# A change to a kernel

A Trainium2 kernel in Tile for eight cores. Each change is traced through the code before it is run; then its result is given, and at the end why.

## The inputs

From the reference program:

~~~python
D_MODEL = 2048
BATCH = 1
SEQ = 256
DEPTH = 1
CHUNK = 64
MIX_WIDTH = D_MODEL
CONV_CH = MIX_WIDTH // 2
SSM_CH = MIX_WIDTH - CONV_CH
CONV_WIDTH = 31
SSM_GROUP_WIDTH = 16
SSM_GROUPS = SSM_CH // SSM_GROUP_WIDTH
SSM_STATE = 64
IN_COLS = 2 * CONV_CH + 2 * SSM_CH
N_GROUPS = 4
EXPERTS_PER_GROUP = 8
TOP_K = 2
D_EXPERT = 512
EPS = 1e-6
kernel_name = 'hymba_conformer_s5_hmoe_trunk'
~~~

The reference program's inputs, by name, type and shape, before any split over the cores:

~~~text
x: bfloat16 [1, 256, 2048]
c: bfloat16 [1, 2048]
w_ada: bfloat16 [1, 2048, 12288]
b_ada: bfloat16 [1, 12288]
norm1_g: bfloat16 [1, 2048]
w_in: bfloat16 [1, 2048, 4096]
conv_w: bfloat16 [1, 31, 1024]
conv_b: bfloat16 [1, 1024]
conv_ln_g: bfloat16 [1, 1024]
conv_ln_b: bfloat16 [1, 1024]
ssm_a_re: bfloat16 [1, 64, 64]
ssm_a_im: bfloat16 [1, 64, 64]
ssm_b_re: bfloat16 [1, 64, 64, 16]
ssm_b_im: bfloat16 [1, 64, 64, 16]
ssm_c_re: bfloat16 [1, 64, 16, 64]
ssm_c_im: bfloat16 [1, 64, 16, 64]
ssm_d: bfloat16 [1, 1024]
ssm_log_dt: bfloat16 [1, 64]
out_norm_conv_g: bfloat16 [1, 1024]
out_norm_ssm_g: bfloat16 [1, 1024]
w_out: bfloat16 [1, 2048, 2048]
norm2_g: bfloat16 [1, 2048]
router_group_w: bfloat16 [1, 2048, 4]
router_group_b: bfloat16 [1, 4]
router_expert_w: bfloat16 [1, 4, 2048, 8]
router_expert_b: bfloat16 [1, 4, 8]
exp_w_gate: bfloat16 [1, 4, 8, 2048, 512]
exp_w_up: bfloat16 [1, 4, 8, 2048, 512]
exp_w_down: bfloat16 [1, 4, 8, 512, 2048]
final_norm_g: bfloat16 [2048]
~~~

## The kernel

This version passes the check below. Parts that the changes do not touch are left out, as marked.

~~~python
import numpy as np
import ml_dtypes
import concourse.bass as bass
import concourse.tile as tile
from concourse import mybir
BF = mybir.dt.bfloat16
F32 = mybir.dt.float32
ALU = mybir.AluOpType
AF = mybir.ActivationFunctionType
AX = mybir.AxisListType
RG = [list(range(8))]
ALL8 = ("core_a", "core_b", "hbm")
EPS = 1e-6
MAGIC = 12582912.0
HOOK = None
def input_shard_spec():
    return {
        "conv_w": (None, None, ALL8),
        "conv_b": (None, ALL8),
        "conv_ln_g": (None, ALL8),
        "conv_ln_b": (None, ALL8),
        "ssm_a_re": (None, ALL8, None),
# ... lines 23 to 35 left out
def _const_table():
    q = np.arange(128)
    ident = np.eye(128)
    upper = (q[:, None] < q[None, :]).astype(np.float32)
    ones = np.ones((128, 128))
    same_i = (q[:, None] % 16 == q[None, :] % 16).astype(np.float32)
    gmask = ((q[:, None] // 64) == ((q[None, :] % 32) // 16)).astype(np.float32)
    iota = np.tile(np.arange(256)[None, :], (128, 1))
    e8 = np.zeros((128, 128))
# ... lines 45 to 48 left out
def kernel(tc, ins, outs):
    nc = tc.nc
    V, S, T, G, SP = nc.vector, nc.scalar, nc.tensor, nc.gpsimd, nc.sync
    pid = nc.partition_id()
    out = outs[0]
    def dump(name, ap):
        if HOOK is not None:
            HOOK(nc, name, ap)
    stream = []
    def wload(o, i, depth=3):
        d = SP.dma_start(out=o, in_=i)
        if len(stream) >= depth:
            tc.add_manual_dep(
                d.ins,
                stream[-depth].ins.name,
                mybir.DependencyInfo(mybir.DependencyClass.Sync, mybir.DependencyReason.DATA),
                reason="stream window",
            )
        stream.append(d)
        return d
    with (
        tc.tile_pool(name="big", bufs=1) as big,
        tc.tile_pool(name="mo", bufs=1) as mo,
        tc.tile_pool(name="mid", bufs=1) as mid,
        tc.tile_pool(name="ps", bufs=1, space=bass.MemoryType.PSUM) as pp,
    ):
        K1 = 1024
        where = {}
        def put(pool, base, items):
            off = base
            for nm, kb in items:
                where[nm] = (pool, int(off))
                off += int(kb * 1024)
            return off
# ... lines 83 to 85 left out
        for a, b in (("rnd", "pa"), ("junk", "pb"), ("diag", "pc"), ("q1", "pa"), ("q2", "pb"), ("q3", "pc"), ("q4", "pd"), ("bm0", "pd")):
            where[a] = where[b]
        put(mo, 0, [("wo", 8), ("Y", 16.25), ("XG", 8), ("LG", 2.5), ("dg", 8)])
        where["ypart"] = where["wo"]
        where["xg"] = where["dg"]
        put(mo, 8 * K1, [("sgm0", 2), ("sgm1", 2), ("hm0", 1), ("hm1", 1), ("hmT", 2), ("yE0", 2), ("yE1", 2), ("Sel", 1), ("SelW", 1), ("SWT", 1)])
        end = put(mo, 42.75 * K1, [("zp", 1.25), ("zz", 2), ("u", 1), ("gt", 1), ("sgt", 1), ("valB", 1), ("th", 1), ("yv", 1), ("gt2", 1), ("ys4", 1), ("yc2", 1), ("yhs", 1.125), ("yhc", 1.125), ("vr", 2)])
        end = max(end, put(mo, 42.75 * K1, [("xoT", 1), ("t1", 2), ("t2", 2), ("x1T", 2), ("x1gT", 2), ("sqx", 2), ("x1t", 2)]))
        end = max(end, put(mo, 42.75 * K1, [("ysl", 8), ("O", 8)]))
        end = put(mo, end, [("x1F", 2)])
        put(mo, 34.75 * K1, [("rB0", 1), ("rB1", 1), ("rg0", 2), ("rg1", 2), ("x1gb", 1), ("x1gt", 1)])
        where["x2"] = where["sgm0"]
        where["sq2"] = where["sgm1"]
        where["of"] = where["hm0"]
        def at(shape, dt, name):
            pool, off = where[name]
            return pool.tile(shape, dt, name=name, offset=off)
        def bank(i, shape, dt=F32, name=None):
            return pp.tile(shape, dt, tag=f"bank{i}", name=name or f"bank{i}")
        sched = tc.manual_schedule(engines={mybir.EngineType.PE, mybir.EngineType.DVE, mybir.EngineType.Activation, mybir.EngineType.Pool, mybir.EngineType.SP})
        sched.__enter__()
        ct = mid.tile([46, 128], BF, name="ct")
        SP.dma_start(out=ct[0:16, :], in_=ins["c"][0].rearrange("(k p) -> k p", p=128))
        cst_d = nc.inline_tensor(_const_table(), name="cst_table")
        cst = mid.tile([128, 6 * 128 + 256], BF, name="cst")
        SP.dma_start(out=cst[:], in_=cst_d[:, :])
        ident, upper, ones, same_i, gmask, e8 = [cst[:, 128 * i : 128 * (i + 1)] for i in range(6)]
        iota = cst[:, 768:1024]
        b6 = ins["b_ada"][0].rearrange("(m d) -> m d", m=6)
        ada6 = ins["w_ada"][0].rearrange("(k p) (m d) -> p k m d", p=128, m=6)
        def load_ada(m, kb):
            t = big.tile([128, 16, 256], BF, name=f"wada{m}", offset=int(kb * K1))
            for hh in range(2):
                wload(t[:, 8 * hh : 8 * hh + 8, :], ada6[:, 8 * hh : 8 * hh + 8, m, bass.ds(pid * 256, 256)])
            return t
        rta = mid.tile([8, 128], BF, name="rta")
        rt = mid.tile([37, 128], BF, name="rt")
        ldr = mid.tile([1, 8], BF, name="ldr")
        bts = mid.tile([128, 2, 4, 16], BF, name="bts")
        cts = mid.tile([128, 2, 2, 64], BF, name="cts")
        fr = mid.tile([72, 256], BF, name="fr")
        RWb = mid.tile([128, 2, 36], BF, name="RWb")
        brc = mid.tile([36, 1], BF, name="brc")
        xo = mid.tile([128, 2, 256], BF, name="xo")
        xt = big.tile([128, 2, 2048], BF, name="xt", offset=64 * K1)
# ... lines 131 to 156 left out
        ]
        def some_small(n):
            for o, i in small[:n]:
                SP.dma_start(out=o, in_=i)
            del small[:n]
# ... lines 162 to 167 left out
        win = big.tile([128, 16, 3, 128], BF, name="win", offset=0)
        win3 = big.tile([128, 16, 128], BF, name="win3", offset=64 * K1)
# ... lines 170 to 181 left out
        nhalf = mid.tile([128, 1], F32, name="nhalf")
        G.memset(nhalf[:], -0.5)
        def rsq(o, i):
            G.tensor_tensor(o, i, nhalf[:].to_broadcast([128, i.shape[-1]]), ALU.pow)
        identf = mid.tile([128, 128], F32, name="identf")
        V.tensor_copy(identf[:], ident)
        onesf = mid.tile([128, 128], F32, name="onesf")
        V.memset(onesf[:], 1.0)
        samef = mid.tile([128, 128], F32, name="samef")
        V.tensor_copy(samef[:], same_i)
        ev1 = mid.tile([128, 8, 4], F32, name="ev1")
        ev2 = mid.tile([128, 8, 4], F32, name="ev2")
        ev4 = mid.tile([128, 8, 5], F32, name="ev4")
        Yf = at([128, 2, 8, 258], F32, "Y")
        Y = [Yf[:, i].bitcast(BF) for i in range(2)]
        XG = at([128, 8, 512], BF, "XG")
        LG = at([128, 8, 74], F32, "LG")
        x1F = at([128, 2, 256], F32, "x1F")
        cctx = tc.collective(
            replica_groups=RG,
            shared_outs=[ev1[:], ev2[:], ev4[:], Yf[:], XG[:], LG[:], x1F[:]],
            sems=8,
        )
        cc = cctx.__enter__()
        def bcast(sem, pairs, acquire, **kw):
            inc = 0
            for o, i, pat in pairs:
                inc += cc.remote_dma_broadcast_einops(o, i, remote_sem=cc.sems[sem], repeat=pat, **kw)
            cc.wait_inc(cc.sems[sem], inc, acquire=acquire)
        psc = bank(7, [128, 16], BF, "psc")
        T.transpose(psc[:], ct[0:16, :], ident[0:16, 0:16])
        cT = mid.tile([128, 46], F32, name="cT")
        V.tensor_copy(cT[:, 0:16], psc[:])
        th16 = mid.tile([128, 16], F32, name="th16")
# ... lines 216 to 218 left out
        chl = mid.tile([128, 16, 2], BF, name="chl")
        V.tensor_copy(chl[:, :, 0], th16[:])
        V.tensor_sub(chl[:, :, 1], th16[:], chl[:, :, 0])
        def colmods(ps, m):
            for b in range(2):
                for k in range(16):
                    T.matmul(ps[:, b, :], wada[m][:, k, 128 * b : 128 * b + 128], chl[:, k, :], start=k == 0, stop=k == 15)
        mods = mid.tile([128, 6, 2], F32, name="mods")
        psq = bank(7, [128, 8], BF, "psq")
        T.transpose(psq[:], rta[:], ident[0:8, 0:8])
        pra = mid.tile([128, 8], F32, name="pra")
# ... lines 230 to 232 left out
        sm = mid.tile([128, 24, 4], F32, name="sm")
# ... lines 234 to 258 left out
        ssx = mid.tile([128, 2], F32, name="ssx")
# ... lines 260 to 270 left out
        xT = big.tile([128, 16, 256], BF, name="xT", offset=72 * K1)
# ... lines 272 to 278 left out
        S.activation(cosT, sinT, AF.Sin, scale=3.1415925)
        S.activation(sinT, sinT, AF.Sin, scale=6.283185)
        S.activation(cosT, cosT, AF.Square)
        warm = mid.tile([128, 1], F32, name="warm")
# ... lines 283 to 289 left out
        for m in range(2):
            colmods(psm[:, m], m)
        def keep_warm(n):
            wps = bank(7, [128, 512], F32, "wps")
            for _ in range(n):
                T.matmul(wps[:], ident, xT[:, 0:2, :].rearrange("p k t -> p (k t)"), start=True, stop=True)
# ... lines 296 to 311 left out
        bb = at([128, 3, 4, 16], F32, "bb")
        def fb(ap):
            return ap.unsqueeze(2).to_broadcast([128, 4, 16])
        G.tensor_tensor(bb[:, 0], bts[:, 0], fb(fre), ALU.mult)
# ... lines 316 to 322 left out
        rb = mid.tile([128, 256], F32, name="rb")
# ... lines 324 to 326 left out
        CT = mid.tile([128, 3, 128], F32, name="CT")
# ... lines 328 to 338 left out
        pr_ = mid.tile([128, 37], F32, name="pr_")
        V.tensor_copy(pr_[:], psrt[:])
        dg = at([128, 31, 128], BF, "dg")
        prh = mid.tile([128, 31], F32, name="prh")
# ... lines 343 to 345 left out
        gsc = mid.tile([128, 2], F32, name="gsc")
# ... lines 347 to 349 left out
        gs = mid.tile([128, 16], F32, name="gs")
# ... lines 351 to 353 left out
        hT = big.tile([128, 16, 2, 258], BF, name="hT", offset=80 * K1)
# ... lines 355 to 357 left out
        psp = [bank(i, [128, 257], F32, f"psp{i}") for i in range(4)]
        def pmm(f, k):
            for a in range(2):
                T.matmul(psp[f][:], (win3[:, k, :] if f == 3 else win[:, k, f, :]), hT[:, k, a, 0:257], start=k == 0 and a == 0, stop=k == 15 and a == 1)
# ... lines 362 to 366 left out
        bp = mid.tile([128, 4], F32, name="bp")
        gm4 = gmask.rearrange("p (b g h) -> p b g h", b=4, g=2)
        bm2 = [at([128, 4, 2, 16], F32, f"bm{i}") for i in range(2)]
        BT = at([128, 2, 128], F32, "BT")
# ... lines 371 to 377 left out
        for k in range(16, 31):
            S.activation(dg[:, k, :], ident, AF.Copy, scale=prh[:, k : k + 1])
        def pbias(f, scale=None):
            if scale is None:
                V.tensor_copy(bp[:, f : f + 1], psp[f][:, 256:257])
            else:
                V.tensor_scalar(bp[:, f : f + 1], psp[f][:, 256:257], scale, None, ALU.mult)
            return bp[:, f : f + 1]
        u = at([128, 256], F32, "u")
        V.tensor_tensor(u[:], psp[2][:, 0:256], rb[:], ALU.mult)
        V.tensor_scalar(u[:], u[:], pbias(2), None, ALU.add)
        dump("u", u[:])
        bu = [bank(4 + b, [128, 2, 256], F32, f"bu{b}") for b in range(4)]
        for i in range(2):
            for b in range(4):
                sl = slice(32 * b, 32 * b + 32)
                T.matmul(bu[b][:, i, :], BT[sl, i, :], u[sl, :], start=True, stop=True, tile_position=(32 * b, 0))
        for k in range(16):
            pmm(1, k)
        pa = at([128, 1024], F32, "pa")
        pb = at([128, 1024], F32, "pb")
        pc_ = at([128, 1024], F32, "pc")
        pd = at([128, 1024], F32, "pd")
        def prod(b):
            cl = slice(256 * b, 256 * b + 256)
            br, bi = bu[b][:, 0, :], bu[b][:, 1, :]
            V.tensor_tensor(pa[:, cl], cosT[:, cl], br, ALU.mult)
            V.tensor_tensor(pb[:, cl], sinT[:, cl], bi, ALU.mult)
            G.tensor_tensor(pa[:, cl], pa[:, cl], pb[:, cl], ALU.add)
            V.tensor_tensor(pc_[:, cl], cosT[:, cl], bi, ALU.mult)
            V.tensor_tensor(pd[:, cl], sinT[:, cl], br, ALU.mult)
            G.tensor_tensor(pc_[:, cl], pc_[:, cl], pd[:, cl], ALU.subtract)
        prod(0)
        valB = at([128, 256], F32, "valB")
        V.tensor_tensor(valB[:], psp[0][:, 0:256], rb[:], ALU.mult)
        V.tensor_scalar(valB[:], valB[:], pbias(0), None, ALU.add)
        prod(1)
        th = at([128, 256], F32, "th")
        V.tensor_tensor(th[:], psp[1][:, 0:256], rb[:], ALU.mult)
        S.activation(th[:], th[:], AF.Tanh, scale=0.5, bias=pbias(1, 0.5))
        V.scalar_tensor_tensor(valB[:], th[:], 1.0, valB[:], ALU.add, ALU.mult)
        V.tensor_copy(zp[:, 0, 30:286], valB[:])
        V.tensor_sub(zp[:, 1, 30:286], valB[:], zp[:, 0, 30:286])
        prod(2)
        prod(3)
        psm4 = bank(2, [128, 4, 2, 2], F32, "psm4")
        for m in range(3):
            colmods(psm4[:, m], 2 + m)
        psz = bank(0, [128, 256], F32, "psz")
        for k in range(31):
            for a in range(2):
# ... lines 429 to 431 left out
        zz = at([128, 2, 256], F32, "zz")
# ... lines 433 to 446 left out
        for i in range(2):
            for b in range(2):
                T.matmul(pss[:, 2 * i + b : 2 * i + b + 1], zz[:, i, 128 * b : 128 * b + 128], onesf[:, 0:1], start=True, stop=True)
        st1 = mid.tile([128, 4], F32, name="st1")
        S.copy(st1[:], pss[:])
        bcast(1, [(ev2[:], st1[:], "R p f -> S p R f")], [ev2[:]])
        psy = bank(4, [128, 256], F32, "psy")
        for n, (i, j) in enumerate(((0, 0), (1, 2), (2, 1), (3, 1))):
            for b in range(4):
                sl = slice(32 * b, 32 * b + 32)
                T.matmul(psy[sl, :], CT[:, j, sl], q[i][:, 256 * b : 256 * b + 256], start=n == 0, stop=n == 3, tile_position=(0, 32 * b))
        colmods(psm4[:, 3], 5)
        for k in range(4, 16):
            pmm(3, k)
        sgt = at([128, 256], F32, "sgt")
        V.tensor_tensor(sgt[:], psp[3][:, 0:256], rb[:], ALU.mult)
        S.activation(sgt[:], sgt[:], AF.Tanh, scale=0.5, bias=pbias(3, 0.5))
        def spread(ps, dgt, vals, n):
            V.tensor_tensor(dgt[:], identf[:].unsqueeze(1).to_broadcast([128, n, 128]), vals.unsqueeze(2).to_broadcast([128, n, 128]), ALU.mult)
            T.matmul(ps[:], onesf[:], dgt[:].rearrange("p a t -> p (a t)"), start=True, stop=True)
        ms = mid.tile([128, 4], F32, name="ms")
        msq = mid.tile([128, 2], F32, name="msq")
        V.tensor_reduce(out=ms[:], in_=ev2[:].rearrange("p r f -> p f r"), axis=AX.X, op=ALU.add)
        V.tensor_scalar(ms[:], ms[:], 1.0 / 1024, None, ALU.mult)
        V.tensor_mul(msq[:], ms[:, 0:2], ms[:, 0:2])
        V.scalar_tensor_tensor(msq[:], ms[:, 2:4], EPS, msq[:], ALU.add, ALU.subtract)
        rsq(ms[:, 2:4], msq[:])
        yv = at([128, 256], F32, "yv")
        V.scalar_tensor_tensor(yv[:], u[:], pr_[:, 36:37], psy[:], ALU.mult, ALU.add)
        dump("yv", yv[:])
        gt = at([128, 256], F32, "gt")
        V.tensor_tensor(gt[:], yv[:], yv[:], ALU.mult)
        V.tensor_scalar(gt[:], gt[:], 0.044715, 1.0, ALU.mult, ALU.add)
        V.tensor_tensor(gt[:], gt[:], yv[:], ALU.mult)
        S.activation(gt[:], gt[:], AF.Tanh, scale=0.7978845608028654)
        V.scalar_tensor_tensor(ms[:, 0:2], ms[:, 0:2], -1.0, ms[:, 2:4], ALU.mult, ALU.mult)
        dgm = at([128, 4, 128], F32, "vr")
        psB = bank(5, [128, 512], F32, "psB")
        spread(psB, dgm, ms[:], 4)
        V.scalar_tensor_tensor(gt[:], gt[:], 1.0, yv[:], ALU.add, ALU.mult)
        ys4 = at([128, 256], F32, "ys4")
        V.scalar_tensor_tensor(ys4[:], sgt[:], 1.0, gt[:], ALU.add, ALU.mult)
        dump("ys", ys4[:])
        def send_half(i, y, hlname, sqname, sem):
            hlf = at([128, 258], F32, hlname)
            hl = hlf[:].bitcast(BF)
            sq = at([128, 256], F32, sqname)
            S.activation(hl[:, 0:256], y[:], AF.Copy, scale=gsc[:, i : i + 1])
            S.activation(sq[:], y[:], AF.Square, scale=(0.5, 0.25)[i])
            V.scalar_tensor_tensor(hl[:, 256:512], y[:], gsc[:, i : i + 1], hl[:, 0:256], ALU.mult, ALU.subtract)
            ps = bank(7, [128, 2], F32, "psq2")
            for b in range(2):
                T.matmul(ps[:, b : b + 1], sq[:, 128 * b : 128 * b + 128], onesf[:, 0:1], start=True, stop=True)
            V.tensor_copy(hlf[:, 256:258], ps[:])
            bcast(sem, [(Yf[:, i], hlf[:], "R p f -> S p R f")], [Yf[:, i]])
        send_half(1, ys4, "yhs", "gt2", 2)
        V.tensor_tensor(zz[:, 0, :], zz[:, 0, :], psB[:, 256:512], ALU.mult)
        V.tensor_tensor(zz[:, 0, :], zz[:, 0, :], psB[:, 0:256], ALU.add)
        V.tensor_scalar(zz[:, 0, :], zz[:, 0, :], pr_[:, 32:33], pr_[:, 33:34], ALU.mult, ALU.add)
        S.activation(zz[:, 1, :], zz[:, 0, :], AF.Tanh, scale=0.5)
        yc2 = at([128, 256], F32, "yc2")
        V.scalar_tensor_tensor(yc2[:], zz[:, 1, :], 1.0, zz[:, 0, :], ALU.add, ALU.mult)
        dump("yc", yc2[:])
        send_half(0, yc2, "yhc", "zz", 3)
        xoT = at([128, 2, 256], BF, "xoT")
        psx = bank(6, [128, 2, 2, 128], BF, "psx")
        for c in range(2):
            for b in range(2):
# ... lines 515 to 519 left out
        g2c = mid.tile([128, 2], F32, name="g2c")
        V.scalar_tensor_tensor(g2c[:], sc2, 1.0, n2g, ALU.add, ALU.mult)
        RWf = mid.tile([128, 2, 36], F32, name="RWf")
        V.tensor_copy(RWf[:], RWb[:])
        pay = mid.tile([128, 5], F32, name="pay")
# ... lines 525 to 529 left out
            T.matmul(psk[:], RWf[:, c, :], sh2[:, c : c + 1], start=c == 0, stop=c == 1)
        V.tensor_copy(pay[0:36, 4:5], psk[:])
        bcast(4, [(ev4[:], pay[:], "R p f -> S p R f")], [ev4[:]])
        rg = [None, None]
        acc = [[None, None], [None, None]]
        def half_scale(i):
            sums = mid.tile([128, 2], F32, name=f"sums{i}")
            V.tensor_reduce(out=sums[:], in_=Yf[:, i, :, 256:258].rearrange("p r b -> p b r"), axis=AX.X, op=ALU.add)
            V.tensor_scalar(sums[:], sums[:], 1.0 / 1024, EPS, ALU.mult, ALU.add)
            rsq(sums[:], sums[:])
            psB2 = bank(i, [128, 256], F32, "psB2")
            dgr = at([128, 2, 128], F32, f"rB{i}")
            spread(psB2, dgr, sums[:], 2)
            rg[i] = at([128, 2, 256], F32, f"rg{i}")
            for c in range(2):
                S.activation(rg[i][:, c, :], psB2[:], AF.Copy, scale=gate1[:, c : c + 1])
        def half_mm(i, c):
            acc[i][c] = bank(((2, 4), (3, 6))[i][c], [128, 256], F32, "acc")
            for k in range(8):
                for a in range(2):
                    T.matmul(acc[i][c][:], wo[:, 8 * i + k, 128 * c : 128 * c + 128], Y[i][:, k, 256 * a : 256 * a + 256], start=k == 0 and a == 0, stop=k == 7 and a == 1)
# ... lines 551 to 560 left out
        x1T = at([128, 2, 256], F32, "x1T")
# ... lines 562 to 580 left out
        lgo = mid.tile([128, 74], F32, name="lgo")
# ... lines 582 to 587 left out
        x1gt = at([128, 512], BF, "x1gt")
        S.copy(x1gt[:], psxg[:].rearrange("p b c t -> p (b c t)"))
        bcast(6, [(XG[:], x1gt[:], "R p f -> S p R f")], [XG[:]])
        kc = mid.tile([36, 1], F32, name="kc")
        V.tensor_reduce(out=kc[:], in_=ev4[0:36, :, 4], axis=AX.X, op=ALU.add)
        V.tensor_add(kc[:], kc[:], brc[:])
        kd = mid.tile([36, 36], F32, name="kd")
# ... lines 595 to 597 left out
        kB = mid.tile([128, 36], F32, name="kB")
        V.tensor_copy(kB[:], psk2[:])
        desc = mid.tile([128, 8], F32, name="desc")
        V.tensor_scalar(desc[:], iota[:, 0:8], -1.0, 9.0, ALU.mult, ALU.add)
        wg, wu = {}, {}
        def load_gu(src, g, slot, nm):
            t = big.tile([128, 16, 512], BF, name=nm, offset=16 * K1 * slot)
            sv = src[0, g, 0].rearrange("(k p) f -> p k f", p=128)
            for qq in range(8):
                wload(t[:, 2 * qq : 2 * qq + 2, :], sv[:, 2 * qq : 2 * qq + 2, :], depth=4)
            return t
        slot = 0
        for pr in range(2):
            for g in (2 * pr, 2 * pr + 1):
                wg[g] = load_gu(ins["exp_w_gate"], g, slot, f"wg{g}")
                slot += 1
            for g in (2 * pr, 2 * pr + 1):
                wu[g] = load_gu(ins["exp_w_up"], g, slot, f"wu{g}")
                slot += 1
        lgs = mid.tile([128, 2, 37], F32, name="lgs")
        V.tensor_reduce(out=lgs[:].rearrange("p b e -> p (b e)"), in_=LG[:].rearrange("p r f -> p f r"), axis=AX.X, op=ALU.add)
        rs2 = mid.tile([128, 2], F32, name="rs2")
        V.tensor_scalar(rs2[:], lgs[:, :, 36], 1.0 / 2048, EPS, ALU.mult, ALU.add)
        rsq(rs2[:], rs2[:])
        lg = mid.tile([128, 2, 36], F32, name="lg")
# ... lines 623 to 625 left out
        sc = mid.tile([128, 2, 64], F32, name="sc")
        def first_max(v, n, mx, eq, key):
            V.tensor_reduce(out=mx, in_=v, axis=AX.X, op=ALU.max)
            V.tensor_tensor(eq, v, mx.to_broadcast([128, 2, n]), ALU.is_equal)
            V.tensor_tensor(eq, eq, desc[:, 0:n].unsqueeze(1).to_broadcast([128, 2, n]), ALU.mult)
            V.tensor_reduce(out=key, in_=eq, axis=AX.X, op=ALU.max)
            V.tensor_tensor(eq, eq, key.to_broadcast([128, 2, n]), ALU.is_equal)
        glog = lg[:, :, 0:4]
        gmx, gkey, gsum, m1, m2, k1, k2, dd, w1, w2, wp = [sc[:, :, i : i + 1] for i in range(11)]
        gone, gexp = sc[:, :, 12:16], sc[:, :, 16:20]
        esel, es2, eq1, eq2, e12 = [sc[:, :, 20 + 8 * i : 28 + 8 * i] for i in range(5)]
        first_max(glog, 4, gmx, gone, gkey)
        me = mid.tile([128, 2, 4, 8], F32, name="me")
        for b in range(2):
            V.tensor_tensor(me[:, b], lg[:, b, 4:36].rearrange("p (g e) -> p g e", g=4), gone[:, b].unsqueeze(2).to_broadcast([128, 4, 8]), ALU.mult)
        V.tensor_reduce(out=esel, in_=me[:].rearrange("p b g e -> p b e g"), axis=AX.X, op=ALU.add)
# ... lines 642 to 645 left out
        cw = mid.tile([128, 2, 4], F32, name="cw")
        mk = mid.tile([128, 2, 4], F32, name="mk")
        mkr = mid.tile([128, 2, 4], F32, name="mkr")
        mkb = mid.tile([128, 2, 4], BF, name="mkb")
        V.tensor_tensor(mkb[:], gone, e12[:, :, bass.ds(pid, 1)].to_broadcast([128, 2, 4]), ALU.mult)
        V.tensor_tensor(mkr[:], mkb[:], rs2[:].unsqueeze(2).to_broadcast([128, 2, 4]), ALU.mult)
        NS = 64
# ... lines 653 to 656 left out
        pos = mid.tile([128, 2, 4], F32, name="pos")
        V.tensor_copy(pos[:], pspos[:])
        Sel = at([128, 2, 4, NS], BF, "Sel")
        SelW = at([128, 2, 4, NS], BF, "SelW")
# ... lines 661 to 666 left out
        for k2i in range(8):
            pg = bank(k2i % 4, [128, 2, 4 * NS], F32, "pg")
            for kk in range(2):
                for b in range(2):
                    T.matmul(pg[:, kk, :], XGv[:, k2i, b, 128 * kk : 128 * kk + 128], Sel[:, b].rearrange("p g s -> p (g s)"), start=b == 0, stop=b == 1)
            V.tensor_scalar(xg[:, 2 * k2i, :], pg[:, 0, :], ev4[:, k2i, 0:1], None, ALU.add)
            S.activation(xg[:, 2 * k2i + 1, :], pg[:, 1, :], AF.Identity, bias=ev4[:, k2i, 1:2])
        psx1 = bank(6, [128, 2, 2, 128], F32, "psx1")
        for b in range(2):
            for c in range(2):
                T.transpose(psx1[:, b, c, :], x1T[:, c, 128 * b : 128 * b + 128], identf[:])
        x1t = at([128, 512], F32, "x1t")
        S.copy(x1t[:], psx1[:].rearrange("p b c t -> p (b c t)"))
        inc = cc.remote_dma_broadcast_einops(x1F[:].rearrange("p b c -> p (b c)"), x1t[:], remote_sem=cc.sems[7], rearrange="R (S i) f -> S (R i) f", sizes={"i": 16})
        cc.wait_inc(cc.sems[7], inc, acquire=[x1F[:]])
        cctx.__exit__(None, None, None)
        dump("x1F", x1F[:])
        psf = bank(1, [128, 2, 256], F32, "psf")
        T.matmul(psf[:, 0, :], e8[64:72, :], fr[64:72], start=True, stop=True, tile_position=(64, 0))
        gex = mid.tile([128, 8, 16], F32, name="gex")
        for b in range(2):
            V.tensor_copy(gex[:], ev4[:, :, 2 + b : 3 + b].to_broadcast([128, 8, 16]))
            T.matmul(psf[:, 1, 128 * b : 128 * b + 128], gex[:].rearrange("p r i -> p (r i)"), identf[:], start=True, stop=True)
        gfg2 = mid.tile([128, 2, 256], F32, name="gfg2")
        S.copy(gfg2[:], psf[:])
        gfF, gate2F = gfg2[:, 0, :], gfg2[:, 1, :]
        V.tensor_tensor(gexp, glog, gmx.to_broadcast([128, 2, 4]), ALU.subtract)
        S.activation(gexp, gexp, AF.Exp)
        V.tensor_reduce(out=gsum, in_=gexp, axis=AX.X, op=ALU.add)
# ... lines 696 to 707 left out
        psS = bank(6, [128, 2, 2, 128], BF, "psS")
        for pr in range(2):
            for b in range(2):
                T.transpose(psS[:, pr, b, :], SelW[:, b, 2 * pr : 2 * pr + 2, :].rearrange("p g s -> p (g s)"), ident)
        SWT = at([128, 2, 2, 128], BF, "SWT")
        V.tensor_copy(SWT[:], psS[:])
        hmT = at([128, 2, 4, 128], BF, "hmT")
        for pr in range(2):
            pg = bank(0 + 2 * pr, [128, 512], F32, "pgate")
            pu = bank(1 + 2 * pr, [128, 512], F32, "pup")
            for ps, ww in ((pg, wg), (pu, wu)):
                for k in range(16):
                    for j in range(2):
                        g = 2 * pr + j
                        T.matmul(
                            ps[64 * j : 64 * j + 64, :],
                            xg[:, k, NS * g : NS * g + NS],
                            ww[g][:, k, :],
                            start=k == 0,
                            stop=k == 15,
                            tile_position=(0, 64 * j),
                        )
            sgm = at([128, 512], F32, f"sgm{pr}")
            S.activation(sgm[:], pg[:], AF.Tanh, scale=0.5)
            V.scalar_tensor_tensor(sgm[:], sgm[:], 1.0, pg[:], ALU.add, ALU.mult)
            hm = at([128, 512], BF, f"hm{pr}")
            V.scalar_tensor_tensor(hm[:], sgm[:], 0.5, pu[:], ALU.mult, ALU.mult)
            pst = bank(4 + pr, [128, 4, 128], BF, "pstm")
            for k in range(4):
                T.transpose(pst[:, k, :], hm[:, 128 * k : 128 * k + 128], ident)
            V.tensor_copy(hmT[:, pr], pst[:])
        ypart = at([128, 2, 4, 512], BF, "ypart")
        ysl = at([128, 8, 2, 256], BF, "ysl")
        O = at([128, 2, 2048], BF, "O")
        wdv = ins["exp_w_down"][0, :, 0].rearrange("g (k p) c -> p g k c", p=128)
        wd = []
        for j in range(4):
            t = big.tile([128, 4, 4, 512], BF, name=f"wd{j}", offset=16 * K1 * j)
            for g in range(4):
                wload(t[:, g], wdv[:, g, :, 512 * j : 512 * j + 512])
            wd.append(t)
        cctx = tc.collective(replica_groups=RG, shared_outs=[ysl[:], O[:]], sems=6)
        cc = cctx.__enter__()
        for j in range(4):
            yE = at([128, 2, 512], BF, f"yE{j % 2}")
            for pr in range(2):
                py = bank(pr, [128, 512], F32, "py")
                for k in range(4):
                    for jj in range(2):
                        g = 2 * pr + jj
                        T.matmul(
                            py[64 * jj : 64 * jj + 64, :],
# ... lines 760 to 765 left out
                if pr == 0:
                    V.tensor_copy(yE[:, pr, :], py[:])
                else:
                    S.copy(yE[:, pr, :], py[:])
            inc = 0
            for b in range(2):
                pc = bank(2 + b, [128, 512], F32, "pc")
                for pr in range(2):
                    T.matmul(pc[:], SWT[:, pr, b, :], yE[:, pr, :], start=pr == 0, stop=pr == 1)
                if b == 0:
                    V.tensor_copy(ypart[:, b, j, :], pc[:])
                else:
                    S.copy(ypart[:, b, j, :], pc[:])
                inc += cc.remote_dma_broadcast_einops(
                    ysl[32 * j : 32 * j + 32, :, b, :], ypart[:, b, j, :], remote_sem=cc.sems[j], rearrange="R (S i) (q c) -> S (q i) R c", sizes={"i": 16, "q": 2}
                )
            cc.wait_inc(cc.sems[j], inc, acquire=[ysl[32 * j : 32 * j + 32]])
        pyf = bank(4, [128, 2, 256], F32, "pyf")
        for r in range(8):
            T.matmul(pyf[:].rearrange("p b c -> p (b c)"), ident, ysl[:, r].rearrange("p b c -> p (b c)"), start=r == 0, stop=r == 7)
        x2 = at([128, 2, 256], F32, "x2")
        sq2 = at([128, 2, 256], F32, "sq2")
        ss3 = mid.tile([128, 2], F32, name="ss3")
        V.tensor_tensor(x2[:], pyf[:], gate2F.unsqueeze(1).to_broadcast([128, 2, 256]), ALU.mult)
        V.tensor_add(x2[:], x2[:], x1F[:])
        for b in range(2):
            S.activation(sq2[:, b], x2[:, b], AF.Square, accum_out=ss3[:, b : b + 1])
        psv3 = bank(7, [128, 2], F32, "psv3")
        T.matmul(psv3[:], samef[:], ss3[:], start=True, stop=True)
        rs3 = mid.tile([128, 2], F32, name="rs3")
        V.tensor_scalar(rs3[:], psv3[:], 1.0 / 2048, EPS, ALU.mult, ALU.add)
        rsq(rs3[:], rs3[:])
        of = at([128, 2, 256], BF, "of")
        for b in range(2):
            V.scalar_tensor_tensor(of[:, b], x2[:, b], rs3[:, b : b + 1], gfF, ALU.mult, ALU.mult)
            inc = cc.remote_dma_broadcast_einops(O[:, b], of[:, b], remote_sem=cc.sems[4 + b], repeat="R (r i) c -> S (R i) (r c)", sizes={"i": 16})
            cc.wait_inc(cc.sems[4 + b], inc, acquire=[O[:, b]])
        cctx.__exit__(None, None, None)
        ov = out[0].rearrange("(b p) d -> p b d", p=128)
        SP.dma_start(out=ov[:, 0, :], in_=O[:, 0, :])
        S.dma_start(out=ov[:, 1, :], in_=O[:, 1, :])
        sched.__exit__(None, None, None)
~~~

## The check

Each version is built for the chip and then run in the instruction-level simulator with its race detector on. The run must end, and the outputs must be finite and agree with the reference within bounds. A version can fail by a data race, a semaphore race, a deadlock, NaN or inf, wrong values, a read of memory that it has not written, or a refusal by the build. The simulator fills memory that was never written with NaN and refuses most reads of bytes that still belong to an earlier tile. Tile gives a tile its slot at its first write; tiles of one tag take their slots in the order in which the code first writes them, while other ready work may be reordered; a deadlock over slots is found when the kernel is built. The race detector takes semaphore waits and drains, with what follows from them, as order. Queue order serves between TensorE's matmuls and transposes, except in the row-tile case below; on another engine it does not order a compute instruction's write after an earlier compute instruction's read, whatever the distance. It also counts as data races, when nothing orders them, two engines on one PSUM bank and 32-partition quadrant, reads included; two matmuls from different row tiles of one tiling mode into one bank and quadrant; and two Pool instructions in which different Q7 cores both read or both write the same 16 partitions, the cores being counted from each operand's start partition. A wait on an engine's compute instruction covers its earlier compute instructions. Most reads of SBUF or PSUM bytes last written under another tensor's name are refused, padding included.

## Change 1, to the kernel above

~~~diff
--- before.py
+++ after.py
@@ -88,11 +88,14 @@
         put(mo, 0, [("wo", 8), ("Y", 16.25), ("XG", 8), ("LG", 2.5), ("dg", 8)])
         where["ypart"] = where["wo"]
         where["xg"] = where["dg"]
-        put(mo, 8 * K1, [("sgm0", 2), ("sgm1", 2), ("hm0", 1), ("hm1", 1), ("hmT", 2), ("yE0", 2), ("yE1", 2), ("Sel", 1), ("SelW", 1), ("SWT", 1)])
+        where["wd0"] = where["Y"]
+        put(mo, 24.25 * K1, [("sgm0", 2), ("sgm1", 2), ("hm0", 1), ("hm1", 1), ("hmT", 2)])
+        put(mo, 32.25 * K1, [("Sel", 1), ("SelW", 1)])
+        put(mo, 34.75 * K1, [("yE0", 2), ("yE1", 2)])
         end = put(mo, 42.75 * K1, [("zp", 1.25), ("zz", 2), ("u", 1), ("gt", 1), ("sgt", 1), ("valB", 1), ("th", 1), ("yv", 1), ("gt2", 1), ("ys4", 1), ("yc2", 1), ("yhs", 1.125), ("yhc", 1.125), ("vr", 2)])
         end = max(end, put(mo, 42.75 * K1, [("xoT", 1), ("t1", 2), ("t2", 2), ("x1T", 2), ("x1gT", 2), ("sqx", 2), ("x1t", 2)]))
         end = max(end, put(mo, 42.75 * K1, [("ysl", 8), ("O", 8)]))
-        end = put(mo, end, [("x1F", 2)])
+        end = end = put(mo, end, [("x1F", 2), ("SWT", 1), ("yq", 2)])
         put(mo, 34.75 * K1, [("rB0", 1), ("rB1", 1), ("rg0", 2), ("rg1", 2), ("x1gb", 1), ("x1gt", 1)])
         where["x2"] = where["sgm0"]
         where["sq2"] = where["sgm1"]
@@ -387,13 +390,19 @@
         V.tensor_tensor(u[:], psp[2][:, 0:256], rb[:], ALU.mult)
         V.tensor_scalar(u[:], u[:], pbias(2), None, ALU.add)
         dump("u", u[:])
+        for k in range(16):
+            pmm(1, k)
         bu = [bank(4 + b, [128, 2, 256], F32, f"bu{b}") for b in range(4)]
         for i in range(2):
             for b in range(4):
                 sl = slice(32 * b, 32 * b + 32)
                 T.matmul(bu[b][:, i, :], BT[sl, i, :], u[sl, :], start=True, stop=True, tile_position=(32 * b, 0))
-        for k in range(16):
-            pmm(1, k)
+        valB = at([128, 256], F32, "valB")
+        V.tensor_tensor(valB[:], psp[0][:, 0:256], rb[:], ALU.mult)
+        V.tensor_scalar(valB[:], valB[:], pbias(0), None, ALU.add)
+        th = at([128, 256], F32, "th")
+        V.tensor_tensor(th[:], psp[1][:, 0:256], rb[:], ALU.mult)
+        S.activation(th[:], th[:], AF.Tanh, scale=0.5, bias=pbias(1, 0.5))
         pa = at([128, 1024], F32, "pa")
         pb = at([128, 1024], F32, "pb")
         pc_ = at([128, 1024], F32, "pc")
@@ -408,21 +417,13 @@
             V.tensor_tensor(pd[:, cl], sinT[:, cl], br, ALU.mult)
             G.tensor_tensor(pc_[:, cl], pc_[:, cl], pd[:, cl], ALU.subtract)
         prod(0)
-        valB = at([128, 256], F32, "valB")
-        V.tensor_tensor(valB[:], psp[0][:, 0:256], rb[:], ALU.mult)
-        V.tensor_scalar(valB[:], valB[:], pbias(0), None, ALU.add)
-        prod(1)
-        th = at([128, 256], F32, "th")
-        V.tensor_tensor(th[:], psp[1][:, 0:256], rb[:], ALU.mult)
-        S.activation(th[:], th[:], AF.Tanh, scale=0.5, bias=pbias(1, 0.5))
         V.scalar_tensor_tensor(valB[:], th[:], 1.0, valB[:], ALU.add, ALU.mult)
         V.tensor_copy(zp[:, 0, 30:286], valB[:])
         V.tensor_sub(zp[:, 1, 30:286], valB[:], zp[:, 0, 30:286])
+        prod(1)
         prod(2)
         prod(3)
         psm4 = bank(2, [128, 4, 2, 2], F32, "psm4")
-        for m in range(3):
-            colmods(psm4[:, m], 2 + m)
         psz = bank(0, [128, 256], F32, "psz")
         for k in range(31):
             for a in range(2):
@@ -450,17 +451,8 @@
         st1 = mid.tile([128, 4], F32, name="st1")
         S.copy(st1[:], pss[:])
         bcast(1, [(ev2[:], st1[:], "R p f -> S p R f")], [ev2[:]])
-        psy = bank(4, [128, 256], F32, "psy")
-        for n, (i, j) in enumerate(((0, 0), (1, 2), (2, 1), (3, 1))):
-            for b in range(4):
-                sl = slice(32 * b, 32 * b + 32)
-                T.matmul(psy[sl, :], CT[:, j, sl], q[i][:, 256 * b : 256 * b + 256], start=n == 0, stop=n == 3, tile_position=(0, 32 * b))
-        colmods(psm4[:, 3], 5)
         for k in range(4, 16):
             pmm(3, k)
-        sgt = at([128, 256], F32, "sgt")
-        V.tensor_tensor(sgt[:], psp[3][:, 0:256], rb[:], ALU.mult)
-        S.activation(sgt[:], sgt[:], AF.Tanh, scale=0.5, bias=pbias(3, 0.5))
         def spread(ps, dgt, vals, n):
             V.tensor_tensor(dgt[:], identf[:].unsqueeze(1).to_broadcast([128, n, 128]), vals.unsqueeze(2).to_broadcast([128, n, 128]), ALU.mult)
             T.matmul(ps[:], onesf[:], dgt[:].rearrange("p a t -> p (a t)"), start=True, stop=True)
@@ -471,6 +463,18 @@
         V.tensor_mul(msq[:], ms[:, 0:2], ms[:, 0:2])
         V.scalar_tensor_tensor(msq[:], ms[:, 2:4], EPS, msq[:], ALU.add, ALU.subtract)
         rsq(ms[:, 2:4], msq[:])
+        sgt = at([128, 256], F32, "sgt")
+        V.tensor_tensor(sgt[:], psp[3][:, 0:256], rb[:], ALU.mult)
+        S.activation(sgt[:], sgt[:], AF.Tanh, scale=0.5, bias=pbias(3, 0.5))
+        psy = bank(4, [128, 256], F32, "psy")
+        for n, (i, j) in enumerate(((0, 0), (1, 2), (2, 1), (3, 1))):
+            for b in range(4):
+                sl = slice(32 * b, 32 * b + 32)
+                T.matmul(psy[sl, :], CT[:, j, sl], q[i][:, 256 * b : 256 * b + 256], start=n == 0, stop=n == 3, tile_position=(0, 32 * b))
+        V.scalar_tensor_tensor(ms[:, 0:2], ms[:, 0:2], -1.0, ms[:, 2:4], ALU.mult, ALU.mult)
+        dgm = at([128, 4, 128], F32, "vr")
+        psB = bank(5, [128, 512], F32, "psB")
+        spread(psB, dgm, ms[:], 4)
         yv = at([128, 256], F32, "yv")
         V.scalar_tensor_tensor(yv[:], u[:], pr_[:, 36:37], psy[:], ALU.mult, ALU.add)
         dump("yv", yv[:])
@@ -479,14 +483,16 @@
         V.tensor_scalar(gt[:], gt[:], 0.044715, 1.0, ALU.mult, ALU.add)
         V.tensor_tensor(gt[:], gt[:], yv[:], ALU.mult)
         S.activation(gt[:], gt[:], AF.Tanh, scale=0.7978845608028654)
-        V.scalar_tensor_tensor(ms[:, 0:2], ms[:, 0:2], -1.0, ms[:, 2:4], ALU.mult, ALU.mult)
-        dgm = at([128, 4, 128], F32, "vr")
-        psB = bank(5, [128, 512], F32, "psB")
-        spread(psB, dgm, ms[:], 4)
+        colmods(psm4[:, 0], 2)
+        colmods(psm4[:, 1], 3)
         V.scalar_tensor_tensor(gt[:], gt[:], 1.0, yv[:], ALU.add, ALU.mult)
         ys4 = at([128, 256], F32, "ys4")
         V.scalar_tensor_tensor(ys4[:], sgt[:], 1.0, gt[:], ALU.add, ALU.mult)
         dump("ys", ys4[:])
+        V.tensor_tensor(zz[:, 0, :], zz[:, 0, :], psB[:, 256:512], ALU.mult)
+        V.tensor_tensor(zz[:, 0, :], zz[:, 0, :], psB[:, 0:256], ALU.add)
+        V.tensor_scalar(zz[:, 0, :], zz[:, 0, :], pr_[:, 32:33], pr_[:, 33:34], ALU.mult, ALU.add)
+        S.activation(zz[:, 1, :], zz[:, 0, :], AF.Tanh, scale=0.5)
         def send_half(i, y, hlname, sqname, sem):
             hlf = at([128, 258], F32, hlname)
             hl = hlf[:].bitcast(BF)
@@ -500,14 +506,12 @@
             V.tensor_copy(hlf[:, 256:258], ps[:])
             bcast(sem, [(Yf[:, i], hlf[:], "R p f -> S p R f")], [Yf[:, i]])
         send_half(1, ys4, "yhs", "gt2", 2)
-        V.tensor_tensor(zz[:, 0, :], zz[:, 0, :], psB[:, 256:512], ALU.mult)
-        V.tensor_tensor(zz[:, 0, :], zz[:, 0, :], psB[:, 0:256], ALU.add)
-        V.tensor_scalar(zz[:, 0, :], zz[:, 0, :], pr_[:, 32:33], pr_[:, 33:34], ALU.mult, ALU.add)
-        S.activation(zz[:, 1, :], zz[:, 0, :], AF.Tanh, scale=0.5)
+        colmods(psm4[:, 2], 4)
         yc2 = at([128, 256], F32, "yc2")
         V.scalar_tensor_tensor(yc2[:], zz[:, 1, :], 1.0, zz[:, 0, :], ALU.add, ALU.mult)
         dump("yc", yc2[:])
         send_half(0, yc2, "yhc", "zz", 3)
+        colmods(psm4[:, 3], 5)
         xoT = at([128, 2, 256], BF, "xoT")
         psx = bank(6, [128, 2, 2, 128], BF, "psx")
         for c in range(2):
@@ -530,6 +534,10 @@
             T.matmul(psk[:], RWf[:, c, :], sh2[:, c : c + 1], start=c == 0, stop=c == 1)
         V.tensor_copy(pay[0:36, 4:5], psk[:])
         bcast(4, [(ev4[:], pay[:], "R p f -> S p R f")], [ev4[:]])
+        sel67 = mid.tile([128, 2, 128], BF, name="sel67")
+        V.memset(sel67[:], 0.0)
+        for i in range(2):
+            V.tensor_copy(sel67[:, i, 96 + 16 * i : 112 + 16 * i], same_i[:, 0:16])
         rg = [None, None]
         acc = [[None, None], [None, None]]
         def half_scale(i):
@@ -588,6 +596,14 @@
         x1gt = at([128, 512], BF, "x1gt")
         S.copy(x1gt[:], psxg[:].rearrange("p b c t -> p (b c t)"))
         bcast(6, [(XG[:], x1gt[:], "R p f -> S p R f")], [XG[:]])
+        psx1 = bank(6, [128, 2, 2, 128], F32, "psx1")
+        for b in range(2):
+            for c in range(2):
+                T.transpose(psx1[:, b, c, :], x1T[:, c, 128 * b : 128 * b + 128], identf[:])
+        x1t = at([128, 512], F32, "x1t")
+        S.copy(x1t[:], psx1[:].rearrange("p b c t -> p (b c t)"))
+        inc = cc.remote_dma_broadcast_einops(x1F[:].rearrange("p b c -> p (b c)"), x1t[:], remote_sem=cc.sems[7], rearrange="R (S i) f -> S (R i) f", sizes={"i": 16})
+        cc.wait_inc(cc.sems[7], inc, acquire=[x1F[:]])
         kc = mid.tile([36, 1], F32, name="kc")
         V.tensor_reduce(out=kc[:], in_=ev4[0:36, :, 4], axis=AX.X, op=ALU.add)
         V.tensor_add(kc[:], kc[:], brc[:])
@@ -599,6 +615,15 @@
         V.tensor_copy(kB[:], psk2[:])
         desc = mid.tile([128, 8], F32, name="desc")
         V.tensor_scalar(desc[:], iota[:, 0:8], -1.0, 9.0, ALU.mult, ALU.add)
+        psf = bank(1, [128, 2, 256], F32, "psf")
+        T.matmul(psf[:, 0, :], e8[64:72, :], fr[64:72], start=True, stop=True, tile_position=(64, 0))
+        gex = mid.tile([128, 8, 16], F32, name="gex")
+        for b in range(2):
+            V.tensor_copy(gex[:], ev4[:, :, 2 + b : 3 + b].to_broadcast([128, 8, 16]))
+            T.matmul(psf[:, 1, 128 * b : 128 * b + 128], gex[:].rearrange("p r i -> p (r i)"), identf[:], start=True, stop=True)
+        gfg2 = mid.tile([128, 2, 256], F32, name="gfg2")
+        S.copy(gfg2[:], psf[:])
+        gfF, gate2F = gfg2[:, 0, :], gfg2[:, 1, :]
         wg, wu = {}, {}
         def load_gu(src, g, slot, nm):
             t = big.tile([128, 16, 512], BF, name=nm, offset=16 * K1 * slot)
@@ -614,6 +639,13 @@
             for g in (2 * pr, 2 * pr + 1):
                 wu[g] = load_gu(ins["exp_w_up"], g, slot, f"wu{g}")
                 slot += 1
+        wdv = ins["exp_w_down"][0, :, 0].rearrange("g (k p) c -> p g k c", p=128)
+        chunks = [(0, 512), (512, 512), (1024, 512), (1536, 256), (1792, 256)]
+        def load_wd(t, c0, w):
+            for g in range(4):
+                wload(t[:, g], wdv[:, g, :, c0 : c0 + w])
+            return t
+        wd = [load_wd(at([128, 4, 4, 512], BF, "wd0"), 0, 512)]
         lgs = mid.tile([128, 2, 37], F32, name="lgs")
         V.tensor_reduce(out=lgs[:].rearrange("p b e -> p (b e)"), in_=LG[:].rearrange("p r f -> p f r"), axis=AX.X, op=ALU.add)
         rs2 = mid.tile([128, 2], F32, name="rs2")
@@ -671,48 +703,10 @@
                     T.matmul(pg[:, kk, :], XGv[:, k2i, b, 128 * kk : 128 * kk + 128], Sel[:, b].rearrange("p g s -> p (g s)"), start=b == 0, stop=b == 1)
             V.tensor_scalar(xg[:, 2 * k2i, :], pg[:, 0, :], ev4[:, k2i, 0:1], None, ALU.add)
             S.activation(xg[:, 2 * k2i + 1, :], pg[:, 1, :], AF.Identity, bias=ev4[:, k2i, 1:2])
-        psx1 = bank(6, [128, 2, 2, 128], F32, "psx1")
-        for b in range(2):
-            for c in range(2):
-                T.transpose(psx1[:, b, c, :], x1T[:, c, 128 * b : 128 * b + 128], identf[:])
-        x1t = at([128, 512], F32, "x1t")
-        S.copy(x1t[:], psx1[:].rearrange("p b c t -> p (b c t)"))
-        inc = cc.remote_dma_broadcast_einops(x1F[:].rearrange("p b c -> p (b c)"), x1t[:], remote_sem=cc.sems[7], rearrange="R (S i) f -> S (R i) f", sizes={"i": 16})
-        cc.wait_inc(cc.sems[7], inc, acquire=[x1F[:]])
         cctx.__exit__(None, None, None)
         dump("x1F", x1F[:])
-        psf = bank(1, [128, 2, 256], F32, "psf")
-        T.matmul(psf[:, 0, :], e8[64:72, :], fr[64:72], start=True, stop=True, tile_position=(64, 0))
-        gex = mid.tile([128, 8, 16], F32, name="gex")
-        for b in range(2):
-            V.tensor_copy(gex[:], ev4[:, :, 2 + b : 3 + b].to_broadcast([128, 8, 16]))
-            T.matmul(psf[:, 1, 128 * b : 128 * b + 128], gex[:].rearrange("p r i -> p (r i)"), identf[:], start=True, stop=True)
-        gfg2 = mid.tile([128, 2, 256], F32, name="gfg2")
-        S.copy(gfg2[:], psf[:])
-        gfF, gate2F = gfg2[:, 0, :], gfg2[:, 1, :]
-        V.tensor_tensor(gexp, glog, gmx.to_broadcast([128, 2, 4]), ALU.subtract)
-        S.activation(gexp, gexp, AF.Exp)
-        V.tensor_reduce(out=gsum, in_=gexp, axis=AX.X, op=ALU.add)
-        V.tensor_tensor(dd, m2, m1, ALU.subtract)
-        S.activation(dd, dd, AF.Exp)
-        V.scalar_tensor_tensor(w1, dd, 1.0, gsum, ALU.add, ALU.mult)
-        V.reciprocal(w1, w1)
-        V.tensor_tensor(w2, w1, dd, ALU.mult)
-        V.tensor_tensor(w1, w1, eq1[:, :, bass.ds(pid, 1)], ALU.mult)
-        V.tensor_tensor(w2, w2, eq2[:, :, bass.ds(pid, 1)], ALU.mult)
-        V.tensor_tensor(wp, w1, w2, ALU.add)
-        V.tensor_tensor(cw[:], gone, wp.to_broadcast([128, 2, 4]), ALU.mult)
-        for b in range(2):
-            for g in range(4):
-                V.tensor_scalar(SelW[:, b, g, :], iota[:, 0:NS], pos[:, b, g : g + 1], cw[:, b, g : g + 1], ALU.is_equal, ALU.mult)
-        psS = bank(6, [128, 2, 2, 128], BF, "psS")
-        for pr in range(2):
-            for b in range(2):
-                T.transpose(psS[:, pr, b, :], SelW[:, b, 2 * pr : 2 * pr + 2, :].rearrange("p g s -> p (g s)"), ident)
-        SWT = at([128, 2, 2, 128], BF, "SWT")
-        V.tensor_copy(SWT[:], psS[:])
         hmT = at([128, 2, 4, 128], BF, "hmT")
-        for pr in range(2):
+        def expert_mm(pr):
             pg = bank(0 + 2 * pr, [128, 512], F32, "pgate")
             pu = bank(1 + 2 * pr, [128, 512], F32, "pup")
             for ps, ww in ((pg, wg), (pu, wu)):
@@ -727,31 +721,64 @@
                             stop=k == 15,
                             tile_position=(0, 64 * j),
                         )
+            return pg, pu
+        def expert_act(pr, pg, pu):
             sgm = at([128, 512], F32, f"sgm{pr}")
             S.activation(sgm[:], pg[:], AF.Tanh, scale=0.5)
             V.scalar_tensor_tensor(sgm[:], sgm[:], 1.0, pg[:], ALU.add, ALU.mult)
             hm = at([128, 512], BF, f"hm{pr}")
             V.scalar_tensor_tensor(hm[:], sgm[:], 0.5, pu[:], ALU.mult, ALU.mult)
+            return hm
+        def expert_tr(pr, hm):
             pst = bank(4 + pr, [128, 4, 128], BF, "pstm")
             for k in range(4):
                 T.transpose(pst[:, k, :], hm[:, 128 * k : 128 * k + 128], ident)
             V.tensor_copy(hmT[:, pr], pst[:])
-        ypart = at([128, 2, 4, 512], BF, "ypart")
+        gu0 = expert_mm(0)
+        V.tensor_tensor(gexp, glog, gmx.to_broadcast([128, 2, 4]), ALU.subtract)
+        S.activation(gexp, gexp, AF.Exp)
+        V.tensor_reduce(out=gsum, in_=gexp, axis=AX.X, op=ALU.add)
+        V.tensor_tensor(dd, m2, m1, ALU.subtract)
+        S.activation(dd, dd, AF.Exp)
+        V.scalar_tensor_tensor(w1, dd, 1.0, gsum, ALU.add, ALU.mult)
+        V.reciprocal(w1, w1)
+        V.tensor_tensor(w2, w1, dd, ALU.mult)
+        V.tensor_tensor(w1, w1, eq1[:, :, bass.ds(pid, 1)], ALU.mult)
+        V.tensor_tensor(w2, w2, eq2[:, :, bass.ds(pid, 1)], ALU.mult)
+        V.tensor_tensor(wp, w1, w2, ALU.add)
+        V.tensor_tensor(cw[:], gone, wp.to_broadcast([128, 2, 4]), ALU.mult)
+        for b in range(2):
+            for g in range(4):
+                V.tensor_scalar(SelW[:, b, g, :], iota[:, 0:NS], pos[:, b, g : g + 1], cw[:, b, g : g + 1], ALU.is_equal, ALU.mult)
+        psS = bank(6, [128, 2, 2, 128], BF, "psS")
+        for pr in range(2):
+            for b in range(2):
+                T.transpose(psS[:, pr, b, :], SelW[:, b, 2 * pr : 2 * pr + 2, :].rearrange("p g s -> p (g s)"), ident)
+        SWT = at([128, 2, 2, 128], BF, "SWT")
+        V.tensor_copy(SWT[:], psS[:])
+        hm0 = expert_act(0, *gu0)
+        gu1 = expert_mm(1)
+        expert_tr(0, hm0)
+        hm1 = expert_act(1, *gu1)
+        expert_tr(1, hm1)
+        for i, (c0, w) in enumerate(chunks[1:]):
+            off = (0, 16, 32, 40)[i]
+            wd.append(load_wd(big.tile([128, 4, 4, w], BF, name=f"wd{i + 1}", offset=off * K1), c0, w))
+        ypart = at([128, 8 * 512], BF, "ypart")
         ysl = at([128, 8, 2, 256], BF, "ysl")
+        yq = at([128, 2, 512], BF, "yq")
         O = at([128, 2, 2048], BF, "O")
-        wdv = ins["exp_w_down"][0, :, 0].rearrange("g (k p) c -> p g k c", p=128)
-        wd = []
-        for j in range(4):
-            t = big.tile([128, 4, 4, 512], BF, name=f"wd{j}", offset=16 * K1 * j)
-            for g in range(4):
-                wload(t[:, g], wdv[:, g, :, 512 * j : 512 * j + 512])
-            wd.append(t)
-        cctx = tc.collective(replica_groups=RG, shared_outs=[ysl[:], O[:]], sems=6)
+        cctx = tc.collective(replica_groups=RG, shared_outs=[ysl[:], yq[:], O[:]], sems=7)
         cc = cctx.__enter__()
-        for j in range(4):
-            yE = at([128, 2, 512], BF, f"yE{j % 2}")
+        x2 = at([128, 2, 256], F32, "x2")
+        sq2 = at([128, 2, 256], F32, "sq2")
+        ss3 = mid.tile([128, 2], F32, name="ss3")
+        of = at([128, 2, 256], BF, "of")
+        pyf = bank(4, [128, 512], F32, "pyf")
+        for j, (c0, w) in enumerate(chunks):
+            yE = at([128, 2, w], BF, f"yE{j % 2}")
             for pr in range(2):
-                py = bank(pr, [128, 512], F32, "py")
+                py = bank(pr, [128, w], F32, "py")
                 for k in range(4):
                     for jj in range(2):
                         g = 2 * pr + jj
@@ -767,26 +794,33 @@
                     V.tensor_copy(yE[:, pr, :], py[:])
                 else:
                     S.copy(yE[:, pr, :], py[:])
+            yp = ypart[:, 2 * c0 : 2 * c0 + 2 * w].rearrange("p (b c) -> p b c", b=2)
             inc = 0
             for b in range(2):
-                pc = bank(2 + b, [128, 512], F32, "pc")
+                pc = bank(2 + b, [128, w], F32, "pc")
                 for pr in range(2):
                     T.matmul(pc[:], SWT[:, pr, b, :], yE[:, pr, :], start=pr == 0, stop=pr == 1)
                 if b == 0:
-                    V.tensor_copy(ypart[:, b, j, :], pc[:])
+                    V.tensor_copy(yp[:, b, :], pc[:])
                 else:
-                    S.copy(ypart[:, b, j, :], pc[:])
-                inc += cc.remote_dma_broadcast_einops(
-                    ysl[32 * j : 32 * j + 32, :, b, :], ypart[:, b, j, :], remote_sem=cc.sems[j], rearrange="R (S i) (q c) -> S (q i) R c", sizes={"i": 16, "q": 2}
-                )
-            cc.wait_inc(cc.sems[j], inc, acquire=[ysl[32 * j : 32 * j + 32]])
-        pyf = bank(4, [128, 2, 256], F32, "pyf")
-        for r in range(8):
-            T.matmul(pyf[:].rearrange("p b c -> p (b c)"), ident, ysl[:, r].rearrange("p b c -> p (b c)"), start=r == 0, stop=r == 7)
-        x2 = at([128, 2, 256], F32, "x2")
-        sq2 = at([128, 2, 256], F32, "sq2")
-        ss3 = mid.tile([128, 2], F32, name="ss3")
-        V.tensor_tensor(x2[:], pyf[:], gate2F.unsqueeze(1).to_broadcast([128, 2, 256]), ALU.mult)
+                    S.copy(yp[:, b, :], pc[:])
+                if w == 512:
+                    inc += cc.remote_dma_broadcast_einops(
+                        ysl[32 * j : 32 * j + 32, :, b, :], yp[:, b, :], remote_sem=cc.sems[j], rearrange="R (S i) (q c) -> S (q i) R c", sizes={"i": 16, "q": 2}
+                    )
+            if w == 512:
+                cc.wait_inc(cc.sems[j], inc, acquire=[ysl[32 * j : 32 * j + 32]])
+            else:
+                i = j - 3
+                inc = cc.remote_dma_broadcast_einops(yq[:, i, :], ypart[:, 2 * c0 : 2 * c0 + 2 * w], remote_sem=cc.sems[j], rearrange="R (S i) f -> S (R i) f", sizes={"i": 16})
+                cc.wait_inc(cc.sems[j], inc, acquire=[yq[:, i, :]])
+            if j == 2:
+                for r in range(8):
+                    T.matmul(pyf[:], ident[0:96, :], ysl[0:96, r].rearrange("p b c -> p (b c)"), start=r == 0, stop=False)
+            if j == 3:
+                T.matmul(pyf[:], sel67[:, 0, :], yq[:, 0, :], start=False, stop=False)
+        T.matmul(pyf[:], sel67[:, 1, :], yq[:, 1, :], start=False, stop=True)
+        V.tensor_tensor(x2[:], pyf[:].rearrange("p (b c) -> p b c", b=2), gate2F.unsqueeze(1).to_broadcast([128, 2, 256]), ALU.mult)
         V.tensor_add(x2[:], x2[:], x1F[:])
         for b in range(2):
             S.activation(sq2[:, b], x2[:, b], AF.Square, accum_out=ss3[:, b : b + 1])
@@ -795,11 +829,10 @@
         rs3 = mid.tile([128, 2], F32, name="rs3")
         V.tensor_scalar(rs3[:], psv3[:], 1.0 / 2048, EPS, ALU.mult, ALU.add)
         rsq(rs3[:], rs3[:])
-        of = at([128, 2, 256], BF, "of")
         for b in range(2):
             V.scalar_tensor_tensor(of[:, b], x2[:, b], rs3[:, b : b + 1], gfF, ALU.mult, ALU.mult)
-            inc = cc.remote_dma_broadcast_einops(O[:, b], of[:, b], remote_sem=cc.sems[4 + b], repeat="R (r i) c -> S (R i) (r c)", sizes={"i": 16})
-            cc.wait_inc(cc.sems[4 + b], inc, acquire=[O[:, b]])
+            inc = cc.remote_dma_broadcast_einops(O[:, b], of[:, b], remote_sem=cc.sems[5 + b], repeat="R (r i) c -> S (R i) (r c)", sizes={"i": 16})
+            cc.wait_inc(cc.sems[5 + b], inc, acquire=[O[:, b]])
         cctx.__exit__(None, None, None)
         ov = out[0].rearrange("(b p) d -> p b d", p=128)
         SP.dma_start(out=ov[:, 0, :], in_=O[:, 0, :])
~~~

### Trace

1. The diff, in order.
 - Layout: `wd0` takes Y (8 K). `sgm*`, `hm*`, `hmT` go to 24.25 K, `Sel`/`SelW` to 32.25 K, `yE*` to 34.75 K. `SWT` (1 K) and `yq` (2 K) follow `x1F`.
 - New `sel67` in `mid`.
 - `psx1`/`x1F` (bank 6, sem 7) and `psf`/`gfg2` (bank 1) move earlier; `wd0` is prefetched.
 - The expert loop becomes `expert_mm`, `expert_act`, `expert_tr`; `SelW` and `SWT` come after the first `expert_mm`.
 - Down projection: five chunks, `pyf` accumulated in parts (bank 4), `sems=7`.

2. Space in `mo`. Before, `end = max(...)`: the first list adds 16.5 K to 42.75 K, giving 59.25 K; the second gives 55.75 K; `ysl`, `O` give 58.75 K. So `x1F` ended at 61.25 K. Now `x1F` 59.25–61.25, `SWT` 61.25–62.25, `yq` 62.25–64.25. The pool grows by 3 KiB to 65,792 bytes.

3. Space in `big`. `load_gu` places eight 16 KiB tiles at `16 * K1 * slot`, the last ending at 128 KiB: 131,072 bytes. The new `wd1`–`wd4` end at 48 K. With `mo` this makes 196,864 bytes, so the sum with `mid` has to be made in bytes.

4. Space in `mid`, each printed tile rounded to 32 bytes per partition.
 - `nhalf`, `identf`, `onesf`, `samef`: 1,568. `ev1`, `ev2`, `ev4`: 416. Running 7,328.
 - `cT`, `th16`, `chl`, `mods`, `pra`, `sm`, `ssx`, `warm`: 864. Running 8,192.
 - `rb` 1024, `CT` 1536, `pr_` 160, `prh` 128, `gsc`, `gs`, `bp` 128: 2,976. Running 11,168.
 - `st1`, `ms`, `msq`, `g2c`, `RWf`, `pay`, `sums0/1`, `lgo`: 832. Running 12,000.
 - `kc` to `pos`: 1,952. Running 13,952.
 - `gex` 512, `gfg2` 2048, `ss3`, `rs3` 64: 16,576.
 - New `sel67`, 2·128·2 = 512: 17,088.
 
 Total: 131,072 + 65,792 + 17,088 = 213,952. The Trainium skill's SBUF page gives 224 KiB active less 16 KiB descriptor scratch, about 208 KiB, or 212,992 bytes. The sum is 960 bytes over.

5. Does the count agree with the passing code? There it is 131,072 + 62,720 + 16,576 = 210,368, which fits with 2,624 bytes to spare. The change adds 3,072 + 512 = 3,584. Could the rounding be the cause? Unrounded, `mid` comes to 16,530 and the total to 213,394, still 402 over. Any tile in a left-out line only adds. `bufs=1` and distinct names give every `mid` tile its own bytes, so nothing printed folds them. The one soft point is the page's "≈" on 208 KiB.

6. Do the new overlays strike live data? `wd0` is written by SP DMA over `Yf`, whose readers (`half_mm`, `half_scale`) come earlier in code; the tile release orders them. `Sel` lies over LG, read by the `lgs` reduction before. `sgm0` lies over XG, whose reads end in the `pg` loop. `yE0` lies over `xg`, last read in `expert_mm(1)`, before the chunk loop. Closed by Tile's release of each earlier tile.

7. `wd1`–`wd4` at 0, 16, 32, 40 K cover `wg0`, `wg1`, `wu0`. These are read in `expert_mm(0)`, and the loads stand after `expert_tr(1, hm1)`. `wd3` is 4·4·256·2 = 8 KiB, 32–40, and `wd4` is 40–48. No overlap among them.

8. `ypart` slices: j=0 covers 0:1024, j=2 covers 2048:3072, j=3 covers 3072:3584, j=4 covers 3584:4096. The quarter sends place source R's rows for destination S at partition 16R+i of `yq`. `sel67[:, i]` holds `same_i[:, 0:16]` at columns 96+16i, so the matmul sums over R into partitions 96–111 and 112–127, the places of column groups 6 and 7. `V.memset(sel67[:], 0.0)` fills the rest.

9. `pyf`: at j=2 the first matmul has `start=r == 0` with `ident[0:96, :]`, K=96, M=128, so all 128 partitions are written, zeros from 96 up. `ysl[0:96]` is acquired by the waits of j=0..2. Then `sel67` terms add with `start=False`, the last after the j=4 wait. Bank 4's earlier `pstm` was read by `V.tensor_copy(hmT[:, pr], pst[:])` first. Rows 96–127 of `ysl` are never read. Sound.

10. Semaphores: chunks use 0..4, the output uses `5 + b` = 5, 6, and `sems=7` covers them. `x1F` still uses sem 7 of the first collective and is sent before its exit.

11. Moved `colmods`: `psm4` is now filled by `colmods(psm4[:, 3], 5)` just before `xoT`. The lines that read `psm4` are left out. Before the change the fourth quarter was filled after line 446, so no read of that quarter stood earlier; for the other three quarters the printed lines do not settle it. The `wada` tiles likewise have to stay live; the printed overwriting loads into `big` come later.

12. Moved front part: `pmm(1)` fills bank 1 before `th` reads `psp[1]`; `bu` uses banks 4–7. `psB` in bank 5 follows `prod(1)`'s reads of `bu[1]`. `zz[:, 1]` is read by `yc2` before `send_half(0, yc2, "yhc", "zz", 3)` retakes that place. `psf` in bank 1 reads `ev4`, already acquired for `kc`. All closed by tile dependencies.

13. Weighing: the data flow of the new tail holds. The strongest finding is the byte total, over the limit with or without rounding, while the earlier version fits under it by less than the growth. It would be met at build, before any run. The remaining doubts are the exact limit and the unseen readers of `psm4`. The forecast is a refusal by the build for lack of SBUF space.

Verdict before the run: the build refuses it (chance of passing: 27 in 100).

### Result

The version was refused by the build.

~~~text
ValueError: Not enough space for pool "mid" with 16.6875 kb per partition, max_allocated=0 in MemoryType.SB. There was 15.59375 kb per partition left
Pool allocated at kernel.py:72
~~~

## Trying a fix

Steps 2 to 4 found this fault: `mid` needs 16.6875 kb, the 17,088 bytes counted there, but 15.59375 kb, or 15,968 bytes, is left. The excess is 1,120 bytes, so moving `SWT` (1,024) alone is too little; `yq` (2,048) is enough, over dead `xg` bytes.

~~~diff
--- before.py
+++ after.py
@@ -92,9 +92,9 @@
         put(mo, 24.25 * K1, [("sgm0", 2), ("sgm1", 2), ("hm0", 1), ("hm1", 1), ("hmT", 2)])
         put(mo, 32.25 * K1, [("Sel", 1), ("SelW", 1)])
-        put(mo, 34.75 * K1, [("yE0", 2), ("yE1", 2)])
+        put(mo, 34.75 * K1, [("yE0", 2), ("yE1", 2), ("yq", 2)])
         end = put(mo, 42.75 * K1, [("zp", 1.25), ("zz", 2), ("u", 1), ("gt", 1), ("sgt", 1), ("valB", 1), ("th", 1), ("yv", 1), ("gt2", 1), ("ys4", 1), ("yc2", 1), ("yhs", 1.125), ("yhc", 1.125), ("vr", 2)])
         end = max(end, put(mo, 42.75 * K1, [("xoT", 1), ("t1", 2), ("t2", 2), ("x1T", 2), ("x1gT", 2), ("sqx", 2), ("x1t", 2)]))
         end = max(end, put(mo, 42.75 * K1, [("ysl", 8), ("O", 8)]))
-        end = end = put(mo, end, [("x1F", 2), ("SWT", 1), ("yq", 2)])
+        end = put(mo, end, [("x1F", 2), ("SWT", 1)])
         put(mo, 34.75 * K1, [("rB0", 1), ("rB1", 1), ("rg0", 2), ("rg1", 2), ("x1gb", 1), ("x1gt", 1)])
         where["x2"] = where["sgm0"]
~~~

`mo` now ends at 62.25 K, which leaves 18,016 bytes for the 17,088 of `mid`, 928 to spare. `yq` takes 38.75 to 40.75 K, behind `yE1`, over `xg`, whose last read in `expert_mm(1)` precedes the second collective; `hmT`, `wd0` and `ysl` lie elsewhere. The remaining risk is a fault that the refusal hid, above all the later `colmods`, whose `psm4` readers and `wada` places are not printed. Chance of passing: 70 in 100.

The patched version passed the check.

The run confirms that `mid` now fits and that no second fault hid behind the refusal; it was in the simulator, not on a chip. The patch cures the fault: `mo` really needs less space. No part of the change is given up; `yq` merely has to wait for the last `xg` read, as `yE0` already does. The place from 40.75 to 42.75 KiB, also inside `xg`, would serve as well.

## Why change 1 failed

The SBUF budget per partition decides the case: `big`, `mo` and `mid` have to fit together in what the Trainium skill's SBUF page puts at about 208 KiB. Before the change no rule of placement protected these lines, only room: the kernel needs 210,368 bytes and fits. With `big` and `mo` as summed, the space available is 212,832 bytes, 160 under a full 208 KiB; nothing printed explains the 160.

On a chip. The build refuses this version, so no program exists and nothing reaches a chip.

The trace in hindsight. The forecast was right, for the right cause, and step 4 decided it.

Step 4, "960 bytes over", is false: 1,120. With `big` and `mo` as summed, step 5's "2,624 bytes to spare" should be 2,464 and "still 402 over" 562. All three come from taking a full 208 KiB as the limit, whose "≈" step 5 had noted.

The result settles the doubt about the limit, and no tile in a left-out line added to `mid`. Step 11 rested on left-out readers of `psm4`; the patched version keeps those moves and passes. Step 12 names the wrong half of `zz`: the `sq` tile of `send_half(0, yc2, "yhc", "zz", 3)` takes 1 KiB at the start of that place, where `zz[:, 0]` lay, not `zz[:, 1]`; `yc2` reads both halves before, so the order it claims still holds.

To carry over. When a change adds or enlarges tiles while SBUF is nearly full, add up all the SBUF pools that are open together, in bytes with padding, whichever of them grows. Treat the skill page's 208 KiB as approximate, and see whether a new tile can sit on bytes whose last read is already past.
